# A change to a kernel

A Trainium2 kernel in raw Bass. Each change is traced through the code before it is run; then its result is given, and at the end why.

## The inputs

From the reference program:

~~~python
D_MODEL = 1024
BATCH = 1
SEQ = 256
DEPTH = 1
CHUNK = 64
Q_BLOCK = 128
SB_HEAD_DIM = 64
SB_HEADS = D_MODEL // 128
SB_WIDTH = SB_HEADS * SB_HEAD_DIM
SSM_WIDTH = D_MODEL // 2
SSM_GROUP = 16
SSM_GROUPS = SSM_WIDTH // SSM_GROUP
SSM_STATE = 64
N_MEM = 256
XA_HEADS = 4
XA_HEAD_DIM = D_MODEL // XA_HEADS
D_FF = 11 * D_MODEL // 4
CONV_WIDTH = 3
RMS_EPS = 1e-6
IN_WIDTH = 3 * SB_WIDTH + SSM_WIDTH + 2 * D_MODEL
DEPTH_2 = 2
GRID_W = 64
CTX_LEN = 256
N_MIXERS = 2
N_HEADS = 8
HEAD_DIM = D_MODEL // N_HEADS
N_GROUPS = 4
EXPERTS_PER_GROUP = 8
N_EXPERTS = N_GROUPS * EXPERTS_PER_GROUP
TOP_K = 2
D_EXPERT = D_MODEL // 2
MOE_BLOCK = 128
N_MOD = 6
EPS = 1e-6
_drawn_inputs = setup_inputs
def setup_inputs(seed=0):
    out = dict(first_inputs(seed))
    for name, value in second_inputs(seed + 1).items():
        if name != "x":
            out[name + "_2"] = value
    return out
def setup_inputs(seed=0):
    import zlib
    import numpy as np
    out = dict(_drawn_inputs(seed))
    spreads = {}
    factors = {'b_gate': 8.0,
     'ssm_a_re': 8.0,
     'ssm_b_re': 3.762,
     'ssm_b_im': 3.493,
     'ssm_c_re': 3.444,
     'ssm_c_im': 3.526,
     'ssm_b_glu': 8.0,
     'ffn_conv_b': 6.322,
     'ctx_2': 3.96,
     'c_ctx_2': 5.771,
     'ada_b_2': 2.747,
     'norm_mix_2': 3.159,
     'norm_ffn_2': 3.941,
     'onorm_a_2': 8.0}
    for name, (base, spread) in spreads.items():
        noise = np.random.default_rng([zlib.crc32(name.encode()), seed]).standard_normal(out[name].shape)
        drawn = base * np.exp(spread * noise) if base else spread * noise
        out[name] = jnp.asarray(drawn.astype(out[name].dtype))
    for name, factor in factors.items():
        out[name] = (out[name] * factor).astype(out[name].dtype)
    return out
~~~

## The kernel

This version passes the check below. Parts that the changes do not touch are left out, as marked.

~~~python
from contextlib import ExitStack
import concourse.bass as bass
from concourse import mybir
from concourse.alu_op_type import AluOpType as ALU
F32 = mybir.dt.float32
U32 = mybir.dt.uint32
I32 = mybir.dt.int32
ACT = mybir.ActivationFunctionType
AX = mybir.AxisListType
P = 128
T = 256
TT = T // P
D = 1024
KC = D // P
# ... lines 15 to 27 left out
FC = D_FF // P
NH = 8
N_EXP, N_GRP, E_GRP = 32, 4, 8
D_EXP = 512
GRID_W = 64
# ... lines 33 to 38 stand in the diff
    def tick(self):
        self.count += self.step
        return self.step
    def at(self, k):
        return self.base + self.step * k
class Kit:
    def __init__(self, nc, ctx, io):
        self.nc, self.ctx, self.io = nc, ctx, io
        self.counters, self.names = {}, {}
        self.tiles, self.issued, self.used = [], 0, 0
        self.slots = RING + EXTRA
        self.landed = [ctx.enter_context(nc.semaphore(f"slot{i}_landed")) for i in range(self.slots)]
        self.queued, self.latest = [0] * self.slots, [-1] * self.slots
        self.slot, self.before, self.first_expert_tile = [], [], {}
# ... lines 53 to 55 left out
        self.own = {n: Counter(ctx.enter_context(nc.semaphore(f"{n}_own_step"))) for n in ("dve", "act", "pool")}
        self.ring = [self.sb(f"ring{i}", [P, SLOT]) for i in range(RING)] + [None] * EXTRA
    def unique(self, name):
        n = self.names[name] = self.names.get(name, 0) + 1
        return name if n == 1 else f"{name}_{n}"
    def sb(self, name, shape, dt=F32, ctx=None):
        return (ctx or self.ctx).enter_context(self.nc.sbuf_tensor(self.unique(name), shape, dt))
# ... lines 63 to 68 stand in the diff
    def stage(self):
        for s in self.counters.values():
            s.base = s.count
        return ExitStack()
# ... lines 73 to 88 left out
    def issue(self, sp, done, until=None):
# ... lines 90 to 111 left out
def queue_columns(K, w, n_total, n=512):
# ... lines 113 to 115 left out
    io = K.io
# ... lines 117 to 137 left out
def stage_setup(K):
    nc, io = K.nc, K.io
    rows = vector_rows(K)
    n_rows = sum(a.shape[0] for _, a in rows)
    n_tiles = -(-n_rows // P)
    K.cols, pieces, at = {}, [], 0
    for name, a in rows:
        K.cols[name] = at
# ... lines 146 to 150 left out
    K.params = K.sb("params", [P, n_tiles * P])
    K.ident = K.sb("ident", [P, P])
    K.ones = K.sb("ones", [P, P])
    K.incl = K.sb("incl", [P, 2, P])
    K.after = K.sb("after", [P, P])
    K.xT = K.sb("xT", [P, KC, T])
    K.hT = K.sb("hT", [P, KC, T])
    K.rstd = K.sb("rstd", [P, T])
    K.epsb = K.sb("epsb", [P, 1])
    K.mods = [K.sb(f"mods{l}", [P, 2, 6 * KC]) for l in range(2)]
    K.gains = [K.sb(f"gains{l}", [P, 2, 2, KC]) for l in range(2)]
    loads, x_loads, made = K.counter("setup_loads", 16), K.counter("setup_x", 16), K.counter("setup_made")
    turned, moved = K.counter("rows_turned"), K.counter("rows_moved")
# ... lines 164 to 166 left out
        ps = K.ps("setup_ps", [P, 2, 512], st)
        block = st.enter_context(nc.Block())
        n_sync = len(pieces) // 2
        @block.sync
        def _(sp):
            sp.dma_start(x_rows[:, :, :], io["x"][0].rearrange("(a p) d -> p a d", p=P)).then_inc(x_loads.sem, x_loads.tick())
            for t, r, n, a in pieces[:n_sync]:
                if t == n_tiles - 1:
                    sp.wait_ge(made.sem, made.at(1))
                sp.dma_start(table[r:r + n, t, :], a).then_inc(loads.sem, loads.tick())
            K.issue(sp, 0)
        @block.scalar
        def _(act):
            act.wait_ge(made.sem, made.at(1))
            for t, r, n, a in pieces[n_sync:]:
                act.dma_start(table[r:r + n, t, :], a).then_inc(loads.sem, loads.tick())
# ... lines 183 to 197 left out
        quads = TT * KC // 4
# ... lines 199 to 227 left out
def turn_rows(K, dram, dst, name, rows=None):
    nc = K.nc
    loads, turned, moved = K.counter("rows_landed", 16), K.counter("rows_turned"), K.counter("rows_moved")
# ... lines 231 to 234 left out
        ps = K.ps("rows_ps", [P, 2, 512], st)
        block = st.enter_context(nc.Block())
        if load:
            @block.scalar
            def _(act):
                act.dma_start(rows[:, :, :], dram.rearrange("(a p) d -> p a d", p=P)).then_inc(loads.sem, loads.tick())
# ... lines 241 to 252 left out
        def _(dve):
            for q in range(TT * KC // 4):
                dve.wait_ge(turned.sem, turned.at(q + 1))
                a, c = divmod(4 * q, KC)
                dve.tensor_copy(dst[:, c:c + 4, a * P:(a + 1) * P],
                                         ps[:, q % 2, :].rearrange("p (a n) -> p a n", n=P)).then_inc(moved.sem, moved.tick())
def stage_norm(K, src, dst, gain, shift=None, residual=None, post=None):
    nc = K.nc
    squared, summed, rooted, normed = (K.counter(n) for n in ("norm_squared", "norm_summed", "norm_rooted", "norm_scaled"))
    own = K.own["dve"]
    halves = 2
    with K.stage() as st:
        sq = dst if residual is None and src is not dst else K.sb("norm_sq", [P, KC, T], ctx=st)
        tmp = dst if residual is None else sq
        ss = K.ps("norm_ss", [P, 512], st)
        block = st.enter_context(nc.Block())
# ... lines 269 to 281 left out
        def _(pe):
            for c in range(KC):
                if c % n == 0:
                    pe.wait_ge(squared.sem, squared.at(c // n + 1))
                mm = pe.matmul(ss[:, 0:T], K.ones[:, :], sq[:, c, :], start=c == 0, stop=c == KC - 1)
            mm.then_inc(summed.sem, summed.tick())
        @block.vector
        def _(dve):
            dve.wait_ge(rooted.sem, rooted.at(1))
            dve.reciprocal(K.rstd[:, :], K.rstd[:, :]).then_inc(own.sem, own.tick())
            dve.wait_ge(own.sem, own.count)
            for c in range(KC):
                dve.scalar_tensor_tensor(out=tmp[:, c, :], in0=src[:, c, :], scalar=gain(c), in1=K.rstd[:, :],
                                                   op0=ALU.mult, op1=ALU.mult).then_inc(normed.sem, normed.tick())
        if residual is not None:
            @block.gpsimd
            def _(pool):
                for c in range(KC):
                    pool.wait_ge(normed.sem, normed.at(c + 1))
                    pool.tensor_tensor(dst[:, c, :], tmp[:, c, :], residual[:, c, :], ALU.add)
def linear_stage(K, src, n_chunks, evac, kc=KC, per_tile=4, n=T, beside=None, token_major=()):
    nc = K.nc
    full, free = K.products, K.counter("linear_free")
# ... lines 305 to 308 left out
        ps = K.ps("linear_ps", [P, banks, 512], st)
        pe_steps, act_steps, programs = beside(st) if beside else ({}, {}, None)
        block = st.enter_context(nc.Block())
# ... lines 312 to 335 left out
        def _(act):
            q = 0
            for t in range(tiles):
                if t in act_steps:
                    act_steps[t](act)
                for j in range(TT if t in token_major else min(per_tile, n_chunks - t * per_tile)):
                    act.wait_ge(full.sem, full.at(q + 1))
                    evac(act, t, j, ps[:, q % banks, 0:512 if t in token_major else n]).then_inc(free.sem, free.tick())
                    q += 1
        @block.sync
        def _(sp):
            K.issue(sp, g0 + tiles)
    K.used = g0 + tiles
# ... lines 349 to 353 left out
    scores, scaled, size, soft, masked, sums, arg, weights, causal, mixed, stored = (K.counter(x) for x in names)
# ... lines 355 to 366 left out
        block = st.enter_context(nc.Block())
# ... lines 368 to 466 left out
        def _(sp):
            K.issue(sp, K.used)
def exact_exp(K, dve, out, x, k, r, two_k):
    own = K.own["dve"]
# ... lines 471 to 492 left out
    io = K.io
    loads = K.counter("ssm_loads", 16)
    made, turned, moved, angle, waved = (K.counter(x) for x in ("ssm_made", "rows_turned", "rows_moved", "ssm_angle", "ssm_waved"))
# ... lines 496 to 505 left out
    ps = K.ps("ssm_ps", [P, 3, 512], st)
# ... lines 507 to 528 left out
        act.activation(v(CO), v(PC), ACT.Sin, scale=turn).then_inc(angle.sem, angle.tick())
        act.activation(v(SI), v(PH), ACT.Sin, scale=turn).then_inc(angle.sem, angle.tick())
# ... lines 531 to 678 left out
    drive, spun, scanned, back, y_full, y_skip, y_out, spread = (K.counter(x) for x in
        ("ssm_drive", "ssm_spun", "ssm_scanned", "ssm_back", "ssm_y_full", "ssm_y_skip", "ssm_y_out", "ssm_spread"))
# ... lines 681 to 689 left out
        silued, cleared = K.counter("ada_silued"), K.counter("ada_cleared")
        block = st.enter_context(nc.Block())
# ... lines 692 to 783 left out
        def _(sp):
            K.issue(sp, K.used)
def stage_glu(K, yT, oT):
    gated = K.counter("glu_gated")
# ... lines 788 to 793 left out
        def _(dve):
            for j in range(4):
                dve.wait_ge(free.sem, free.at(j + 1))
                dve.tensor_tensor(oT[:, j, :], yT[:, j, :], sig[:, j, :], ALU.mult).then_inc(gated.sem, gated.tick())
    linear_stage(K, yT, 4, evac, kc=4, beside=lambda st: ({}, {}, programs))
def stage_merge(K, o_attn, o_ssm, gates, dst):
    nc = K.nc
    full, took = K.products, K.counter("merge_took")
# ... lines 802 to 804 left out
        ps = K.ps("merge_ps", [P, 4, 512], st)
        block = st.enter_context(nc.Block())
# ... lines 807 to 820 left out
        def _(dve):
            own = K.own["dve"]
            for c in range(KC):
                dve.wait_ge(full.sem, full.at(c + 1))
                dve.tensor_tensor(tmp[:, c % 2, :, :], ps[:, c % 4, :].rearrange("p (j t) -> p j t", j=2),
                                          gates[:, c:c + KC + 1:KC, :], ALU.mult).then_inc(took.sem, took.tick())
                dve.wait_ge(took.sem, took.at(c + 1))
                dve.tensor_tensor(dst[:, c, :], tmp[:, c % 2, 0, :], tmp[:, c % 2, 1, :], ALU.add)
        @block.sync
        def _(sp):
            K.issue(sp, g0 + 2)
    K.used = g0 + 2
# ... lines 833 to 837 left out
    scores, peak, probs, normed, turned, moved, mixed, stored = (K.counter(x) for x in (
        "xa_scores", "xa_peak", "xa_probs", "xa_normed", "rows_turned", "rows_moved", "xa_mixed", "xa_stored"))
# ... lines 840 to 844 left out
        s_ps = K.ps("xa_s", [P, 2, 512], st)
        t_ps = K.ps("xa_t", [P, 2, 512], st)
        o_ps = K.ps("xa_o", [P, 2, 512], st)
        block = st.enter_context(nc.Block())
# ... lines 849 to 912 left out
    full, base, conved, gelued, made = K.products, K.counter("conv_base"), K.counter("conv_done"), K.counter("ffn_gelued"), K.counter("ffn_made")
# ... lines 914 to 916 left out
        ps = K.ps("ffn_ps", [P, 4, 512], st)
        block = st.enter_context(nc.Block())
# ... lines 919 to 960 left out
        def _(pool):
            for c in range(FC):
                pool.wait_ge(gelued.sem, gelued.at(c + 1))
                pool.tensor_tensor(hid[:, c, :], cv[:, c % 2, 0, :], cv[:, c % 2, 1, :], ALU.mult).then_inc(made.sem, made.tick())
        @block.sync
        def _(sp):
            K.issue(sp, g0 + FC // per)
    K.used = g0 + FC // per
def stage_ffn_down(K, hid, dst, extra):
    nc = K.nc
    full, taken = K.products, K.counter("down_taken")
# ... lines 972 to 974 left out
        ps = K.ps("down_ps", [P, KC, 512], st)
        block = st.enter_context(nc.Block())
# ... lines 977 to 987 left out
        def _(act):
            act.wait_ge(full.sem, full.at(FC))
            for c in range(KC):
                act.activation(dst[:, c, :], ps[:, c, 0:T], ACT.Copy).then_inc(taken.sem, taken.tick())
        extra(block)
        @block.sync
        def _(sp):
            K.issue(sp, g0 + tiles)
    K.used = g0 + tiles
def copy_to(dst):
    return lambda act, t, j, ps: act.activation(dst[:, 4 * t + j, :], ps, ACT.Copy)
def queue_first_block(K):
    io = K.io
# ... lines 1001 to 1019 left out
    gain = lambda name: (lambda c: K.col(name, c))
    with ExitStack() as K.part:
        proj = K.sb("proj", [P, 32, T], ctx=K.part)
# ... lines 1023 to 1038 left out
            K.ada["ps"], K.ada["t_ps"] = K.ps("ada_ps", [P, 512], K.part), K.ps("ada_t", [P, 512], K.part)
# ... lines 1040 to 1045 left out
        linear_stage(K, K.hT, KC, copy_to(proj), beside=lambda st: ({}, {}, ada_finish(K)))
# ... lines 1047 to 1049 left out
        kT = K.sb("xa_kT", [P, KC, T], ctx=K.part)
        v = K.sb("xa_v", [P, TT, D], ctx=K.part)
        qT = K.sb("xa_qT", [P, KC, T], ctx=K.part)
# ... lines 1053 to 1062 left out
def first_block_ffn(K, extra):
    gain = lambda name: (lambda c: K.col(name, c))
# ... lines 1065 to 1071 left out
    K.ada = {"row": K.sb("ada_row", [P, 2, 512], ctx=K.part), "c": K.sb("ada_c", [P, KC, 32], ctx=K.part),
             "parts": K.sb("ada_parts", [P, 2], ctx=K.part)}
def ada_beside(K, first, n):
    full, free, turned = K.products, K.counter("ada_free"), K.counter("ada_turned")
    row, c, parts, ps, t_ps = (K.ada[x] for x in ("row", "c", "parts", "ps", "t_ps"))
    g0 = K.used
    K.used = g0 + n
# ... lines 1079 to 1102 left out
def ada_conditions(K, dve, act):
    silued, cleared = K.counter("ada_silued"), K.counter("ada_cleared")
# ... lines 1105 to 1113 left out
def ada_finish(K):
    added = K.counter("ada_added")
    t_ps = K.ada["t_ps"]
    def programs(block):
        @block.vector
        def _(dve):
            for l in range(2):
                b0 = K.cols[f"ada_b{l}"]
                for v in range(2):
                    at = 2 * 4 * ADA * l + v
                    dve.tensor_tensor(K.mods[l][:, v, :], t_ps[:, at:at + 2 * 4 * ADA - 1:2], K.params[:, b0:b0 + 6 * KC],
                                      ALU.add).then_inc(added.sem, added.tick())
            dve.wait_ge(added.sem, added.at(4))
            for l in range(2):
                for v in range(2):
                    for i, (name, scale) in enumerate(((f"norm_mix{l}", 1), (f"norm_ffn{l}", 4))):
                        g = K.cols[name]
# ... lines 1131 to 1144 stand in the diff
        "norm_squared", "norm_summed", "norm_rooted", "hn_spread", "norm_scaled", "hn_done"))
    inverted = K.counter("hn_inverted")
    with K.stage() as st:
        sq = K.sb("hn_sq", [P, 2, n], ctx=st)
        r = K.sb("hn_r", [NH, n], ctx=st)
        ps = K.ps("hn_ps", [P, 3, 512], st)
        block = st.enter_context(nc.Block())
        @block.scalar
        def _(act):
            for h in range(NH):
                if h >= 2:
                    act.wait_ge(summed.sem, summed.at(h - 1))
                act.activation(sq[:, h % 2, :], t[:, h, 0:n], ACT.Square, scale=eps_scale ** 0.5).then_inc(squared.sem, squared.tick())
            act.wait_ge(summed.sem, summed.at(NH if eps is None else NH + 1))
            act.activation(r[:, :], ps[0:NH, 0, 0:n], ACT.Sqrt,
                           bias=K.epsb[0:NH, :] if eps is None else 0.0).then_inc(rooted.sem, rooted.tick())
# ... lines 1161 to 1178 left out
        def _(dve):
            dve.wait_ge(rooted.sem, rooted.at(1))
            dve.reciprocal(r[:, :], r[:, :]).then_inc(inverted.sem, inverted.tick())
            for h in range(NH):
                dve.wait_ge(spread.sem, spread.at(h + 1))
                dve.scalar_tensor_tensor(out=t[:, h, 0:n], in0=t[:, h, 0:n],
                                                   scalar=scale if gain is None else gain, in1=ps[:, 1 + h % 2, 0:n],
                                                   op0=ALU.mult, op1=ALU.mult).then_inc(scaled.sem, scaled.tick())
        if refill:
            @block.sync
            def _(sp):
                K.issue(sp, K.used)
        if times is not None:
            @block.gpsimd
            def _(pool):
                for h in range(NH):
                    pool.wait_ge(scaled.sem, scaled.at(h + 1))
                    pool.tensor_tensor(t[:, h, 0:n], t[:, h, 0:n], times[:, h, 0:n], ALU.mult).then_inc(done.sem, done.tick())
def delta_setup(K, S):
    loads, made = K.counter("delta_loads", 16), K.counter("delta_made")
    io = K.io
# ... lines 1200 to 1205 left out
                pool.dma_start(S["rows"][:, i, :], io[n].rearrange("a d h -> a (d h)").broadcast_to([P, 2 * NH])).then_inc(loads.sem, loads.tick())
# ... lines 1207 to 1222 left out
BLK = 32
# ... lines 1224 to 1257 left out
    quads = [slice(BLK * b, BLK * b + BLK) for b in range(4)]
# ... lines 1259 to 1263 left out
                act.wait_ge(dl["sized"].sem, dl["sized"].at(2 * NH))
                if g:
                    act.wait_ge(dl["spread"].sem, dl["spread"].at(4 * g))
# ... lines 1267 to 1282 left out
                act.activation(XT[g][r, :, r], mixed_tiles[r], ACT.Copy).then_inc(dl["spread"].sem, dl["spread"].tick())
# ... lines 1284 to 1583 left out
        def _(sp):
            K.issue(sp, g0 + 8, until=g0 + 8)
# ... lines 1586 to 1619 left out
def stage_delta(K, S, qT, kT, v):
# ... lines 1621 to 1626 left out
    with K.stage() as st:
# ... lines 1628 to 1653 left out
        def _(sp):
            K.issue(sp, K.used, until=K.used + 1)
# ... lines 1656 to 1741 left out
        def _(pool):
            own = K.own["pool"]
            pool.memset(T1[:, :, :, :, :], 0.0).then_inc(own.sem, own.tick())
            pool.wait_ge(own.sem, own.count)
            pool.memset(XT[1][:, :, :], 0.0).then_inc(dl["cleared"].sem, dl["cleared"].tick())
        @block.scalar
        def _(act):
            act.wait_ge(K.own["pool"].sem, K.own["pool"].count)
            for what, h, k in delta_schedule():
# ... lines 1751 to 1764 left out
                elif what == "join" and k == 0:
# ... lines 1766 to 1769 left out
                    act.activation(XN[quad(2), 1, :, quad(3)], near_ps(1)[quad(2), :, :], ACT.Copy,
                                   scale=-1.0).then_inc(dl["low1"].sem, dl["low1"].tick())
# ... lines 1772 to 1789 left out
        def _(dve):
            for what, h, k in delta_schedule():
# ... lines 1792 to 1797 left out
                elif what == "join" and k == 0:
                    dve.wait_ge(dl["uv"].sem, dl["uv"].at(4 * h + 1))
                    for i in range(2):
                        rows, cols = quad(2 * i), quad(2 * i + 1)
# ... lines 1802 to 1824 left out
def stage_grid_conv(K, proj, dst):
    made, conved = K.counter("gc_made"), K.counter("conv_done")
    with K.stage() as st:
# ... lines 1828 to 1830 left out
        def _(pool):
            for c in range(KC):
                pool.tensor_tensor(proj[:, 2 * KC + c, :], proj[:, KC + c, :], proj[:, 2 * KC + c, :], ALU.mult).then_inc(made.sem, made.tick())
        @block.vector
        def _(dve):
            own = K.own["dve"]
            for c in range(KC):
# ... lines 1838 to 1845 left out
                    parts = ((0, o[:, GRID_W:], u[:, :-GRID_W]), (2, o[:, :-GRID_W], u[:, GRID_W:]))
                for tap, to, of in parts:
                    dve.scalar_tensor_tensor(out=to, in0=of, scalar=K.col(f"conv_b{tap}", c), in1=to,
# ... lines 1849 to 1862 stand in the diff
        idx = K.sb("rt_idx", [P, TT, 2, 8], U32, ctx=st)
        idf = K.sb("rt_idf", [P, TT, 2, 8], ctx=st)
        sel = K.sb("rt_sel", [P, TT, 8], ctx=st)
        ex = K.sb("rt_ex", [P, TT, 8], ctx=st)
        wt = K.sb("rt_wt", [P, TT, 2, N_EXP], ctx=st)
# ... lines 1868 to 1897 stand in the diff
            pe.matmul(c_ps[:, N_EXP:2 * N_EXP], K.ones[:, :], hot[:, 0, 2, :], start=False, stop=True)
            pe.matmul(c_ps[:, 2 * N_EXP:3 * N_EXP], K.ones[:, :], hot[:, 0, 2, :], start=True, stop=False)
            pe.matmul(c_ps[:, 2 * N_EXP:3 * N_EXP], K.ones[:, :], hot[:, 1, 2, :], start=False,
# ... lines 1901 to 1911 stand in the diff
            act.wait_ge(tops.sem, tops.at(2))
            for t in range(TT):
                act.activation(ex[:, t, 5:6], top[:, t, 1, 1:2], ACT.Exp, bias=sel[:, t, 5:6]).then_inc(exps.sem, exps.tick())
# ... lines 1915 to 1983 stand in the diff
    for p in range(N_EXP // 2):
        for n, rows in (("w1_2", KC), ("w3_2", KC), ("w2_2", D_EXP // P)):
            for e in (2 * p, 2 * p + 1):
                at = len(K.tiles) - K.first_expert_tile[l] if p or n != "w1_2" or e else 0
# ... lines 1988 to 1997 left out
def routing(K, part):
    R = {n: K.sb("route_" + n, [P, TT, N_EXP + 2], ctx=part) for n in ("place", "weight", "left")}
# ... lines 2000 to 2002 left out
def stage_experts(K, l, R, gate):
    nc = K.nc
    fc, H, pairs = D_EXP // P, SLOTS, N_EXP // 2
    full = K.products
# ... lines 2007 to 2013 left out
    with K.stage() as st:
# ... lines 2015 to 2033 left out
        def _(pool):
            pool.iota(iota[:, :], pattern=[[1, H]], base=0, channel_multiplier=0,
                      allow_small_or_imprecise_dtypes=True).then_inc(made.sem, made.tick())
# ... lines 2037 to 2131 left out
        def _(dve):
# ... lines 2133 to 2154 left out
            for p in range(pairs):
                dve.wait_ge(silued.sem, silued.at(p + 1))
                dve.wait_ge(full.sem, step(p, UP3))
                dve.tensor_tensor(hid[:, :].rearrange("s (k q) -> s k q", k=fc), sil[:, :].rearrange("s (q k) -> s k q", k=fc),
                                  u[:, 1, :].rearrange("s (q k) -> s k q", k=fc), ALU.mult).then_inc(hidden.sem, hidden.tick())
# ... lines 2160 to 2166 left out
                dve.wait_ge(full.sem, step(p, Y1))
                dve.tensor_copy(ys[:, p % 2, 512:1024], u[:, 1, :]).then_inc(y1_moved.sem, y1_moved.tick())
            for c in range(KC):
                dve.wait_ge(added.sem, added.at(c // 2 + 1))
                dve.scalar_tensor_tensor(out=K.xT[:, c, :], in0=yT[:, c // 2, c % 2, :], scalar=gate(c), in1=K.xT[:, c, :],
                                         op0=ALU.mult, op1=ALU.add)
        @block.sync
# ... lines 2174 to 2184 stand in the diff
        w3 = K.sb("lf_w3", [P, KC, D_EXP], ctx=st)
        w2 = K.sb("lf_w2", [P, fc, D], ctx=st)
        dg = K.sb("lf_diag", [P, TT, P], ctx=st)
# ... lines 2188 to 2194 left out
        block = st.enter_context(nc.Block())
        @block.sync
        def _(sp):
            left = sp.value_load(R["any_left"][0:1, 0:1], min_val=0, max_val=1)
# ... lines 2199 to 2211 stand in the diff
                with pe.Fori(0, N_EXP) as e:
                    pe.wait_ge(diag, e + 1)
                    pe.matmul(w_ps[:, 0:T], K.ones[:, :], dg[:, :, :].rearrange("p t n -> p (t n)"), start=True, stop=True).then_inc(spread, 1)
                    pe.wait_ge(loads, e * 48 + 48)
                    for f in range(fc):
                        if f >= 2:
                            pe.wait_ge(hidden, e * fc + (f - 1))
# ... lines 2219 to 2222 left out
                        mm.then_inc(gate_up, 1)
                    pe.wait_ge(hidden, e * fc + fc)
                    for f in range(fc):
                        for c in range(KC):
                            mm = pe.matmul(y[:, c // 2, (c % 2) * T:(c % 2 + 1) * T], w2[:, f, c * P:(c + 1) * P], hid[:, f, :],
                                           start=False, stop=False, skip_group_check=True)
                    mm.then_inc(y_done, 1)
        @block.scalar
# ... lines 2231 to 2236 stand in the diff
                        act.wait_ge(gate_up, e * fc + (f + 1))
                        act.activation(sil[:, :], gu[:, f % 2, 0:T], ACT.Silu).then_inc(silued, 1)
        @block.vector
        def _(dve):
            left = dve.value_load(R["any_left"][0:1, 0:1], min_val=0, max_val=1)
            with dve.If(left > 0):
                dve.memset(zero[:, :], 0.0).then_inc(gated, 1)
                with dve.Fori(0, N_EXP) as e:
                    dve.wait_ge(y_done, e + 1)
                    for t in range(TT):
                        ins = dve.tensor_scalar(dg[:, t, :], K.ident[:, :], R["left"][:, t, bass.ds(e, 1)], None, ALU.mult)
                    ins.then_inc(diag, 1)
                    dve.wait_ge(spread, e + 1)
                    dve.tensor_copy(wb[:, :], w_ps[:, 0:T]).then_inc(weights, 1)
# ... lines 2251 to 2260 left out
def stage_output(K, src, out):
    nc = K.nc
    turned, moved, written = K.counter("rows_turned"), K.counter("rows_moved"), K.counter("out_written", 16)
    with K.stage() as st:
        rows = K.sb("out_rows", [P, TT, D], ctx=st)
        ps = K.ps("out_ps", [P, 2, 512], st)
        block = st.enter_context(nc.Block())
        quads = TT * KC // 4
        @block.tensor
        def _(pe):
            for q in range(quads):
                if q >= 2:
                    pe.wait_ge(moved.sem, moved.at(q - 1))
                a, c = divmod(4 * q, KC)
                for j in range(4):
                    mm = pe.transpose(ps[:, q % 2, j * P:(j + 1) * P], src[:, c + j, a * P:(a + 1) * P], K.ident[:, :])
                mm.then_inc(turned.sem, turned.tick())
        @block.vector
        def _(dve):
            for q in range(quads):
                dve.wait_ge(turned.sem, turned.at(q + 1))
                a, c = divmod(4 * q, KC)
                dve.tensor_copy(rows[:, a, c * P:(c + 4) * P], ps[:, q % 2, :]).then_inc(moved.sem, moved.tick())
        @block.sync
        def _(sp):
            for a in range(TT):
                sp.wait_ge(moved.sem, moved.at(2 * (a + 1)))
                sp.dma_start(out[0, a * P:(a + 1) * P, :], rows[:, a, :]).then_inc(written.sem, written.tick())
            sp.wait_ge(written.sem, written.at(TT))
# ... lines 2290 to 2300 left out
def second_block(K):
    mod = lambda l, v, i: (lambda c: K.mods[l][:, v, i * KC + c:i * KC + c + 1])
    gain = lambda l, v, i: (lambda c: K.gains[l][:, v, i, c:c + 1])
    K.routers = K.sb("routers", [P, 2, KC, N_GRP + N_EXP])
    with ExitStack() as part:
        kT = K.sb("dn_kT", [P, NH, 2 * T], ctx=part)
        v = K.sb("dn_v", [P, NH, 2 * T], ctx=part)
        qT = K.sb("dn_qT", [P, NH, T], ctx=part)
# ... lines 2309 to 2317 left out
        with ExitStack() as K.part:
# ... lines 2319 to 2325 left out
            with ExitStack() as front:
                src = K.sb("dn_src", [P, KC, 2 * T], ctx=front)
                turn_rows(K, None, kT[:, :, 0:T], "ctx", rows=S["context"])
                stage_norm(K, kT[:, :, 0:T], src[:, :, T:2 * T], gain(0, 1, 0), shift=mod(0, 1, 0))
                stage_norm(K, K.xT, src[:, :, 0:T], gain(0, 0, 0), shift=mod(0, 0, 0))
                S["Y"] = K.ps("dn_Y", [P, BLK, BLK], K.part)[:, :, :]
# ... lines 2332 to 2358 stand in the diff
        K = Kit(nc, ctx, io)
        queue_first_block(K)
        queue_second_block(K)
# ... lines 2362 to 2388 left out
~~~

## The check

Each version is built for the chip and then run in the instruction-level simulator with its race detector on. The run must end, and the outputs must be finite and agree with the reference within bounds. A version can fail by a data race, a semaphore race, a deadlock, NaN or inf, wrong values, a read of memory that it has not written, or a refusal by the build. The simulator fills memory that was never written with NaN and refuses most reads of bytes that still belong to an earlier tile. The race detector takes semaphore waits and drains, with what follows from them, as order. Queue order serves between TensorE's matmuls and transposes, except in the row-tile case below; on another engine it does not order a compute instruction's write after an earlier compute instruction's read, whatever the distance. It also counts as data races, when nothing orders them, two engines on one PSUM bank and 32-partition quadrant, reads included; two matmuls from different row tiles of one tiling mode into one bank and quadrant; and two Pool instructions in which different Q7 cores both read or both write the same 16 partitions, the cores being counted from each operand's start partition. A wait on an engine's compute instruction covers its earlier compute instructions. Most reads of SBUF or PSUM bytes last written under another tensor's name are refused, padding included.

## Change 1, to the kernel above

~~~diff
--- before.py
+++ after.py
@@ -33,6 +33,10 @@
 SLOTS = 64
 ADA = 12
 ADA_SCAN = 16
+SHARED = {"dl_squared": "squared", "norm_squared": "squared", "dl_sized": "summed", "norm_summed": "summed",
+          "dl_scaled": "scaled", "norm_scaled": "scaled", "merge_took": "taken", "down_taken": "taken", "dg_took": "taken",
+          "rt_made": "made", "gc_made": "made", "ex_made": "made", "ex_silued": "activated", "ffn_gelued": "activated",
+          "ex_added": "added", "ada_added": "added", "rt_full": "logits", "dg_full": "logits"}
 class Counter:
     def __init__(self, sem, step=1):
         self.sem, self.step, self.count, self.base = sem, step, 0, 0
@@ -63,6 +67,7 @@
     def ps(self, name, shape, ctx, dt=F32):
         return ctx.enter_context(self.nc.psum_tensor(self.unique(name), shape, dt))
     def counter(self, name, step=1):
+        name = SHARED.get(name, name)
         if name not in self.counters:
             self.counters[name] = Counter(self.ctx.enter_context(self.nc.semaphore(name)), step)
         return self.counters[name]
@@ -1131,14 +1136,6 @@
                         dve.scalar_tensor_tensor(out=K.gains[l][:, v, i, :], in0=K.mods[l][:, v, scale * KC:(scale + 1) * KC],
                                                  scalar=1.0, in1=K.params[:, g:g + KC], op0=ALU.add, op1=ALU.mult)
     return programs
-def stage_add_gated(K, y, gate):
-    with K.stage() as st:
-        block = st.enter_context(K.nc.Block())
-        @block.vector
-        def _(dve):
-            for c in range(KC):
-                dve.scalar_tensor_tensor(out=K.xT[:, c, :], in0=y[:, c, 0:T], scalar=gate(c), in1=K.xT[:, c, :],
-                                         op0=ALU.mult, op1=ALU.add)
 def stage_head_norm(K, S, t, n, scale, eps_scale=1.0, gain=None, times=None, refill=False, eps=None):
     nc = K.nc
     squared, summed, rooted, spread, scaled, done = (K.counter(x) for x in (
@@ -1849,14 +1846,24 @@
                                                       op0=ALU.mult, op1=ALU.add).then_inc(own.sem, own.tick())
                     dve.wait_ge(own.sem, own.count)
                 dve.tensor_tensor(dst[:, c, :], cv[:, c, :], proj[:, c, :], ALU.mult)
-def stage_router(K, l, hT, R):
+def stage_moe_head(K, l, y, gate, gain, shift, R):
     nc = K.nc
-    full, tops, size, exps, chosen, counted, made = (K.counter(x) for x in (
-        "rt_full", "rt_tops", "rt_size", "rt_exps", "rt_chosen", "rt_counted", "rt_made"))
+    added, squared, scaled, weighed, full, sized, rooted, inverted, biased, moved_bias, rowed, shifted = (K.counter(x) for x in (
+        "ada_added", "norm_squared", "norm_scaled", "rt_weighed", "rt_full", "norm_summed", "norm_rooted", "hn_inverted",
+        "rt_biased", "rt_bias_moved", "rt_rowed", "rt_shifted"))
+    tops, size, exps, chosen, counted, made = (K.counter(x) for x in (
+        "rt_tops", "rt_size", "rt_exps", "rt_chosen", "rt_counted", "rt_made"))
     turned, moved = K.counter("rows_turned"), K.counter("rows_moved")
     NG = N_GRP + N_EXP
     with K.stage() as st:
         rw = K.routers[:, l]
+        rg = K.sb("rt_rg", [P, KC, NG], ctx=st)
+        gx = K.sb("rt_gx", [P, KC, T], ctx=st)
+        sq = K.sb("rt_sq", [P, KC, T], ctx=st)
+        srow = K.sb("rt_srow", [P, D], ctx=st)
+        root = K.sb("rt_root", [P, TT], ctx=st)
+        bias = K.sb("rt_bias", [P, NG], ctx=st)
+        lgt = K.sb("rt_lgt", [P, TT, NG], ctx=st)
         lg = K.sb("rt_lg", [P, TT, 8], ctx=st)
         le = K.sb("rt_le", [P, TT, N_EXP], ctx=st)
         top = K.sb("rt_top", [P, TT, 2, 8], ctx=st)
@@ -1868,30 +1875,63 @@
         iota = K.sb("rt_iota", [P, N_EXP], ctx=st)
         hot = K.sb("rt_hot", [P, TT, 3, N_EXP], ctx=st)
         l_ps = K.ps("rt_ps", [P, 512], st)
+        b_ps = K.ps("rt_bias_ps", [P, 512], st)
+        n_ps = K.ps("rt_sizes", [P, 512], st)
         c_ps = K.ps("rt_counts", [P, 512], st)
+        s_ps = K.ps("rt_srow_ps", [P, 2, 512], st)
         t_ps = K.ps("rt_turn", [P, 2, 512], st)
         block = st.enter_context(nc.Block())
+        quads = [divmod(4 * q, KC) for q in range(TT * KC // 4)]
+        def by_row(rows, c):
+            return rows.rearrange("t (k q) -> t k q", k=KC)[:, :, c * P // KC:(c + 4) * P // KC]
+        @block.sync
+        def _(sp):
+            K.issue(sp, K.used)
         @block.gpsimd
         def _(pool):
+            for k in range(KC):
+                pool.tensor_scalar(rg[:, k, :], rw[:, k, :], gain(k), None, ALU.mult).then_inc(weighed.sem, weighed.tick())
             pool.memset(lg[:, :, :], -BIG).then_inc(made.sem, made.tick())
             pool.memset(R["place"][:, :, N_EXP:], -1.0).then_inc(made.sem, made.tick())
             pool.memset(R["weight"][:, :, N_EXP:], 0.0).then_inc(made.sem, made.tick())
             pool.iota(iota[:, :], pattern=[[1, N_EXP]], base=0, channel_multiplier=0,
                               allow_small_or_imprecise_dtypes=True).then_inc(made.sem, made.tick())
+            for t in range(TT):
+                pool.wait_ge(moved.sem, moved.at(2 * (t + 1)))
+                pool.wait_ge(rowed.sem, rowed.at(2))
+                pool.tensor_tensor(R["tokens"][:, t, :], R["tokens"][:, t, :], srow[:, :], ALU.add).then_inc(shifted.sem, shifted.tick())
         @block.tensor
         def _(pe):
+            for k in range(KC):
+                mm = pe.matmul(b_ps[:, 0:NG], shift(k).broadcast_to([P, P]), rw[:, k, :], start=k == 0, stop=k == KC - 1)
+            mm.then_inc(biased.sem, biased.tick())
             for t in range(TT):
                 for k in range(KC):
-                    mm = pe.matmul(l_ps[:, t * NG:(t + 1) * NG], hT[:, k, t * P:(t + 1) * P], rw[:, k, :],
+                    if t == 0:
+                        pe.wait_ge(weighed.sem, weighed.at(k + 1))
+                        pe.wait_ge(added.sem, added.at(k + 1))
+                    mm = pe.matmul(l_ps[:, t * NG:(t + 1) * NG], K.xT[:, k, t * P:(t + 1) * P], rg[:, k, :],
                                    start=k == 0, stop=k == KC - 1)
             mm.then_inc(full.sem, full.tick())
-            for q in range(TT * KC // 4):
+            for t in range(TT):
+                for k in range(KC):
+                    if t == 0 and k % 2 == 0:
+                        pe.wait_ge(squared.sem, squared.at(k // 2 + 1))
+                    mm = pe.matmul(n_ps[:, t:t + 1], sq[:, k, t * P:(t + 1) * P], K.ones[:, 0:1], start=k == 0, stop=k == KC - 1)
+            mm.then_inc(sized.sem, sized.tick())
+            for q, (a, c) in enumerate(quads):
                 if q >= 2:
                     pe.wait_ge(moved.sem, moved.at(q - 1))
-                a, c = divmod(4 * q, KC)
+                if a == 0:
+                    pe.wait_ge(scaled.sem, scaled.at(c + 4))
                 for j in range(4):
-                    mm = pe.transpose(t_ps[:, q % 2, j * P:(j + 1) * P], hT[:, c + j, a * P:(a + 1) * P], K.ident[:, :])
+                    mm = pe.transpose(t_ps[:, q % 2, j * P:(j + 1) * P], gx[:, c + j, a * P:(a + 1) * P], K.ident[:, :])
                 mm.then_inc(turned.sem, turned.tick())
+                if q < 2:
+                    for j in range(4):
+                        mm = pe.matmul(s_ps[:, q, j * P:(j + 1) * P], shift(4 * q + j).broadcast_to([P, P]), K.ident[:, :],
+                                       start=True, stop=True)
+                    mm.then_inc(moved_bias.sem, moved_bias.tick())
             pe.wait_ge(chosen.sem, chosen.at(1))
             pe.matmul(c_ps[:, 0:N_EXP], K.incl[:, 0, :], hot[:, 0, 2, :], start=True, stop=True)
             pe.matmul(c_ps[:, N_EXP:2 * N_EXP], K.incl[:, 0, :], hot[:, 1, 2, :], start=True, stop=False)
@@ -1901,11 +1941,26 @@
                       stop=True).then_inc(counted.sem, counted.tick())
         @block.scalar
         def _(act):
-            for q in range(TT * KC // 4):
+            for i in range(KC // 2):
+                act.wait_ge(added.sem, added.at(2 * i + 2))
+                act.activation(sq[:, 2 * i:2 * i + 2, :], K.xT[:, 2 * i:2 * i + 2, :], ACT.Square,
+                               scale=D ** -0.5).then_inc(squared.sem, squared.tick())
+            act.wait_ge(biased.sem, biased.at(1))
+            act.activation(bias[:, :], b_ps[:, 0:NG], ACT.Copy).then_inc(rowed.sem, rowed.tick())
+            act.wait_ge(sized.sem, sized.at(1))
+            act.activation(root[:, :], n_ps[:, 0:TT], ACT.Sqrt, bias=K.epsb[:, :]).then_inc(rooted.sem, rooted.tick())
+            for k in range(KC):
+                act.activation(gx[:, k, :], K.xT[:, k, :], ACT.Copy, scale=gain(k)).then_inc(scaled.sem, scaled.tick())
+            for q, (a, c) in enumerate(quads):
                 act.wait_ge(turned.sem, turned.at(q + 1))
-                a, c = divmod(4 * q, KC)
-                by_row = R["tokens"][:, a, :].rearrange("t (k q) -> t k q", k=KC)[:, :, c * P // KC:(c + 4) * P // KC]
-                act.activation(by_row, t_ps[:, q % 2, :].rearrange("t (q k) -> t k q", k=KC), ACT.Copy).then_inc(moved.sem, moved.tick())
+                if q == 0:
+                    act.wait_ge(inverted.sem, inverted.at(1))
+                act.activation(by_row(R["tokens"][:, a, :], c), t_ps[:, q % 2, :].rearrange("t (q k) -> t k q", k=KC), ACT.Copy,
+                               scale=root[:, a:a + 1]).then_inc(moved.sem, moved.tick())
+                if q < 2:
+                    act.wait_ge(moved_bias.sem, moved_bias.at(q + 1))
+                    act.activation(by_row(srow[:, :], c), s_ps[:, q, :].rearrange("t (q k) -> t k q", k=KC),
+                                   ACT.Copy).then_inc(rowed.sem, rowed.tick())
             act.wait_ge(tops.sem, tops.at(1))
             for t in range(TT):
                 act.activation(ex[:, t, 0:N_GRP], lg[:, t, 0:N_GRP], ACT.Exp, bias=sel[:, t, 4:5], accum_out=ex[:, t, 4:5]).then_inc(size.sem, size.tick())
@@ -1915,69 +1970,83 @@
         @block.vector
         def _(dve):
             own = K.own["dve"]
+            for c in range(KC):
+                dve.scalar_tensor_tensor(out=K.xT[:, c, :], in0=y[:, c, 0:T], scalar=gate(c), in1=K.xT[:, c, :],
+                                         op0=ALU.mult, op1=ALU.add).then_inc(added.sem, added.tick())
             dve.wait_ge(made.sem, made.at(4))
+            dve.wait_ge(rooted.sem, rooted.at(1))
+            dve.reciprocal(root[:, :], root[:, :]).then_inc(inverted.sem, inverted.tick())
+            dve.wait_ge(inverted.sem, inverted.at(1))
             dve.wait_ge(full.sem, full.at(1))
-            logits = l_ps[:, 0:TT * NG].rearrange("p (t n) -> p t n", t=TT)
-            dve.tensor_copy(lg[:, :, 0:N_GRP], logits[:, :, 0:N_GRP]).then_inc(own.sem, own.tick())
+            dve.wait_ge(rowed.sem, rowed.at(1))
+            for t in range(TT):
+                dve.scalar_tensor_tensor(out=lgt[:, t, :], in0=l_ps[:, t * NG:(t + 1) * NG], scalar=root[:, t:t + 1],
+                                         in1=bias[:, :], op0=ALU.mult, op1=ALU.add).then_inc(own.sem, own.tick())
+            dve.wait_ge(own.sem, own.count)
+            dve.tensor_copy(lg[:, :, 0:N_GRP], lgt[:, :, 0:N_GRP]).then_inc(own.sem, own.tick())
             dve.wait_ge(own.sem, own.count)
             for t in range(TT):
                 dve.max(top[:, t, 0, :], lg[:, t, :]).then_inc(own.sem, own.tick())
-                dve.wait_ge(own.sem, own.count)
+            dve.wait_ge(own.sem, own.count)
+            for t in range(TT):
                 dve.max_index(idx[:, t, 0, :], top[:, t, 0, :], lg[:, t, :]).then_inc(own.sem, own.tick())
-                dve.wait_ge(own.sem, own.count)
+            dve.tensor_scalar(sel[:, :, 4:5], top[:, :, 0, 0:1], -1.0, None, ALU.mult).then_inc(tops.sem, tops.tick())
+            dve.wait_ge(own.sem, own.count)
             dve.tensor_copy(idf[:, :, 0, :], idx[:, :, 0, :]).then_inc(own.sem, own.tick())
             dve.wait_ge(own.sem, own.count)
-            dve.tensor_scalar(sel[:, :, 4:5], top[:, :, 0, 0:1], -1.0, None, ALU.mult).then_inc(tops.sem, tops.tick())
             for t in range(TT):
                 dve.tensor_scalar(sel[:, t, 0:N_GRP], iota[:, 0:N_GRP], idf[:, t, 0, 0:1], None, ALU.is_equal).then_inc(own.sem, own.tick())
-                dve.wait_ge(own.sem, own.count)
+            dve.wait_ge(own.sem, own.count)
             dve.tensor_scalar(sel[:, :, 0:N_GRP], sel[:, :, 0:N_GRP], -1.0, BIG, ALU.add, ALU.mult).then_inc(own.sem, own.tick())
             dve.wait_ge(own.sem, own.count)
             for t in range(TT):
                 dve.tensor_tensor(le[:, t, :].rearrange("p (g e) -> p g e", g=N_GRP),
-                                           logits[:, t, N_GRP:NG].rearrange("p (g e) -> p g e", g=N_GRP),
+                                           lgt[:, t, N_GRP:NG].rearrange("p (g e) -> p g e", g=N_GRP),
                                            sel[:, t, 0:N_GRP].unsqueeze(2).broadcast_to([P, N_GRP, E_GRP]), ALU.add).then_inc(own.sem, own.tick())
-                dve.wait_ge(own.sem, own.count)
+            dve.wait_ge(own.sem, own.count)
+            for t in range(TT):
                 dve.max(top[:, t, 1, :], le[:, t, :]).then_inc(own.sem, own.tick())
-                dve.wait_ge(own.sem, own.count)
+            dve.wait_ge(own.sem, own.count)
+            for t in range(TT):
                 dve.max_index(idx[:, t, 1, :], top[:, t, 1, :], le[:, t, :]).then_inc(own.sem, own.tick())
-                dve.wait_ge(own.sem, own.count)
+            dve.tensor_scalar(sel[:, :, 5:6], top[:, :, 1, 0:1], -1.0, None, ALU.mult).then_inc(tops.sem, tops.tick())
+            dve.wait_ge(own.sem, own.count)
             dve.tensor_copy(idf[:, :, 1, :], idx[:, :, 1, :]).then_inc(own.sem, own.tick())
-            dve.wait_ge(own.sem, own.count)
-            dve.tensor_scalar(sel[:, :, 5:6], top[:, :, 1, 0:1], -1.0, None, ALU.mult).then_inc(tops.sem, tops.tick())
-            dve.wait_ge(exps.sem, exps.at(2))
-            dve.tensor_scalar(ex[:, :, 6:7], ex[:, :, 5:6], 1.0, None, ALU.add).then_inc(own.sem, own.tick())
-            dve.wait_ge(own.sem, own.count)
-            dve.tensor_tensor(ex[:, :, 6:7], ex[:, :, 6:7], ex[:, :, 4:5], ALU.mult).then_inc(own.sem, own.tick())
-            dve.wait_ge(own.sem, own.count)
-            dve.reciprocal(ex[:, :, 6:7], ex[:, :, 6:7]).then_inc(own.sem, own.tick())
-            dve.wait_ge(own.sem, own.count)
-            dve.tensor_tensor(ex[:, :, 7:8], ex[:, :, 6:7], ex[:, :, 5:6], ALU.mult).then_inc(own.sem, own.tick())
             dve.wait_ge(own.sem, own.count)
             for t in range(TT):
                 for j in range(2):
                     dve.tensor_scalar(hot[:, t, j, :], iota[:, :], idf[:, t, 1, j:j + 1], None,
                                       ALU.is_equal).then_inc(own.sem, own.tick())
-                    dve.wait_ge(own.sem, own.count)
+            dve.wait_ge(own.sem, own.count)
+            dve.tensor_tensor(hot[:, :, 2, :], hot[:, :, 0, :], hot[:, :, 1, :], ALU.add).then_inc(chosen.sem, chosen.tick())
+            dve.wait_ge(exps.sem, exps.at(2))
+            dve.wait_ge(size.sem, size.at(2))
+            dve.tensor_scalar(ex[:, :, 6:7], ex[:, :, 5:6], 1.0, None, ALU.add).then_inc(own.sem, own.tick())
+            dve.wait_ge(own.sem, own.count)
+            dve.tensor_tensor(ex[:, :, 6:7], ex[:, :, 6:7], ex[:, :, 4:5], ALU.mult).then_inc(own.sem, own.tick())
+            dve.wait_ge(own.sem, own.count)
+            dve.reciprocal(ex[:, :, 6:7], ex[:, :, 6:7]).then_inc(own.sem, own.tick())
+            dve.wait_ge(own.sem, own.count)
+            dve.tensor_tensor(ex[:, :, 7:8], ex[:, :, 6:7], ex[:, :, 5:6], ALU.mult).then_inc(own.sem, own.tick())
+            dve.wait_ge(own.sem, own.count)
+            for t in range(TT):
+                for j in range(2):
                     dve.tensor_scalar(wt[:, t, j, :], hot[:, t, j, :], ex[:, t, 6 + j:7 + j], None,
                                       ALU.mult).then_inc(own.sem, own.tick())
-                    dve.wait_ge(own.sem, own.count)
-            dve.tensor_tensor(hot[:, :, 2, :], hot[:, :, 0, :], hot[:, :, 1, :], ALU.add).then_inc(chosen.sem, chosen.tick())
+            dve.wait_ge(own.sem, own.count)
             dve.wait_ge(chosen.sem, chosen.at(1))
             dve.tensor_tensor(R["weight"][:, :, 0:N_EXP], wt[:, :, 0, :], wt[:, :, 1, :], ALU.add).then_inc(own.sem, own.tick())
-            dve.wait_ge(own.sem, own.count)
             dve.wait_ge(counted.sem, counted.at(1))
             places = c_ps[:, 0:2 * N_EXP].rearrange("p (t e) -> p t e", t=TT)
             dve.tensor_tensor(R["place"][:, :, 0:N_EXP], places, hot[:, :, 2, :], ALU.mult).then_inc(own.sem, own.tick())
+            dve.tensor_reduce(sel[:, 0, 6:7], c_ps[:, 2 * N_EXP:3 * N_EXP], AX.X, ALU.max).then_inc(own.sem, own.tick())
             dve.wait_ge(own.sem, own.count)
             dve.tensor_scalar(R["place"][:, :, 0:N_EXP], R["place"][:, :, 0:N_EXP], -1.0, None, ALU.add).then_inc(own.sem, own.tick())
+            dve.tensor_scalar(R["any_left"][:, :], sel[:, 0, 6:7], float(SLOTS), None, ALU.is_gt).then_inc(own.sem, own.tick())
             dve.wait_ge(own.sem, own.count)
             dve.tensor_scalar(R["left"][:, :, 0:N_EXP], R["place"][:, :, 0:N_EXP], float(SLOTS), None, ALU.is_ge).then_inc(own.sem, own.tick())
             dve.wait_ge(own.sem, own.count)
             dve.tensor_tensor(R["left"][:, :, 0:N_EXP], R["left"][:, :, 0:N_EXP], R["weight"][:, :, 0:N_EXP], ALU.mult).then_inc(own.sem, own.tick())
-            dve.tensor_reduce(sel[:, 0, 6:7], c_ps[:, 2 * N_EXP:3 * N_EXP], AX.X, ALU.max).then_inc(own.sem, own.tick())
-            dve.wait_ge(own.sem, own.count)
-            dve.tensor_scalar(R["any_left"][:, :], sel[:, 0, 6:7], float(SLOTS), None, ALU.is_gt).then_inc(own.sem, own.tick())
             dve.wait_ge(own.sem, own.count)
 def queue_experts(K, l):
     io = K.io
@@ -2174,11 +2243,12 @@
         def _(sp):
             K.issue(sp, g0 + 6 * pairs)
     K.used = g0 + 6 * pairs
-def stage_experts_left(K, l, hT, R, gate):
+def stage_experts_left(K, l, R, gate):
     nc, io = K.nc, K.io
     fc = D_EXP // P
-    names = ("loads", "diag", "spread", "weights", "gate_up", "silued", "gated", "hidden", "y")
-    loads, diag, spread, weights, gate_up, silued, gated, hidden, y_done = (
+    names = ("loads", "diag", "spread", "weights", "gate_up", "silued", "gated", "hidden", "y", "turned", "moved")
+    hT = K.hT
+    loads, diag, spread, weights, gate_up, silued, gated, hidden, y_done, turned, moved = (
         K.ctx.enter_context(nc.semaphore(f"left{l}_{n}")) for n in names)
     with K.stage() as st:
         w1 = K.sb("lf_w1", [P, KC, D_EXP], ctx=st)
@@ -2199,13 +2269,20 @@
             with sp.If(left > 0):
                 with sp.Fori(0, N_EXP) as e:
                     sp.wait_ge(y_done, e + 1)
-                    for w, name, k in ((w1, "w1_2", KC), (w3, "w3_2", KC), (w2, "w2_2", fc)):
-                        sp.dma_start(w[:, :, :], io[name][l][bass.ds(e, 1)].rearrange("a (k p) n -> p (a k) n", p=P)).then_inc(loads, 16)
+                    for w, name in ((w1, "w1_2"), (w3, "w3_2")):
+                        sp.dma_start(w[:, :, :], io[name][l][bass.ds(e, 1)].rearrange("a (p k) n -> p (a k) n", p=P)).then_inc(loads, 16)
+                    sp.dma_start(w2[:, :, :], io["w2_2"][l][bass.ds(e, 1)].rearrange("a (k p) n -> p (a k) n", p=P)).then_inc(loads, 16)
         @block.tensor
         def _(pe):
             left = pe.value_load(R["any_left"][0:1, 0:1], min_val=0, max_val=1)
             with pe.If(left > 0):
+                for b in range(4):
+                    t, c = divmod(4 * b, KC)
+                    for j in range(4):
+                        mm = pe.transpose(y[:, b, j * P:(j + 1) * P], R["tokens"][:, t, (c + j) * P:(c + j + 1) * P], K.ident[:, :])
+                    mm.then_inc(turned, 1)
                 pe.wait_ge(gated, 1)
+                pe.wait_ge(moved, 4)
                 for b in range(4):
                     mm = pe.matmul(y[:, b, :], zero[:, 0:P], zero[:, :], start=True, stop=False, skip_group_check=True)
                 mm.then_inc(y_done, 1)
@@ -2231,6 +2308,10 @@
         def _(act):
             left = act.value_load(R["any_left"][0:1, 0:1], min_val=0, max_val=1)
             with act.If(left > 0):
+                for b in range(4):
+                    t, c = divmod(4 * b, KC)
+                    act.wait_ge(turned, b + 1)
+                    act.activation(hT[:, c:c + 4, t * P:(t + 1) * P], y[:, b, :].rearrange("p (k n) -> p k n", k=4), ACT.Copy).then_inc(moved, 1)
                 with act.Fori(0, N_EXP) as e:
                     for f in range(fc):
                         act.wait_ge(gated, e * fc + (f + 1))
@@ -2332,27 +2413,23 @@
                 stage_delta_front(K, S, src, kT, v, qT, K.hT)
             stage_delta(K, S, qT, kT, v)
         stage_head_norm(K, S, qT, T, 1.0, eps_scale=1.0 / P, gain=K.col("onorm"), times=K.hT, refill=True, eps=S["eps"])
-        linear_stage(K, qT, KC, copy_to(kT[:, :, 0:T]))
-        stage_add_gated(K, kT, mod(0, 0, 2))
+        linear_stage(K, qT, KC, copy_to(K.hT))
     with ExitStack() as part:
         R = routing(K, part)
-        stage_norm(K, K.xT, K.hT, gain(0, 0, 1), shift=mod(0, 0, 3))
-        stage_router(K, 0, K.hT, R)
+        stage_moe_head(K, 0, K.hT, mod(0, 0, 2), gain(0, 0, 1), mod(0, 0, 3), R)
         stage_experts(K, 0, R, mod(0, 0, 5))
-        stage_experts_left(K, 0, K.hT, R, mod(0, 0, 5))
-    with ExitStack() as part:
-        proj = K.sb("sc_proj", [P, 3 * KC, T], ctx=part)
-        stage_norm(K, K.xT, K.hT, gain(1, 0, 0), shift=mod(1, 0, 0))
-        linear_stage(K, K.hT, 3 * KC, copy_to(proj))
-        stage_grid_conv(K, proj, K.hT)
-        linear_stage(K, K.hT, KC, copy_to(proj))
-        stage_add_gated(K, proj, mod(1, 0, 2))
+        stage_experts_left(K, 0, R, mod(0, 0, 5))
     with ExitStack() as part:
         R = routing(K, part)
-        stage_norm(K, K.xT, K.hT, gain(1, 0, 1), shift=mod(1, 0, 3))
-        stage_router(K, 1, K.hT, R)
+        with ExitStack() as conv:
+            proj = K.sb("sc_proj", [P, 3 * KC, T], ctx=conv)
+            stage_norm(K, K.xT, K.hT, gain(1, 0, 0), shift=mod(1, 0, 0))
+            linear_stage(K, K.hT, 3 * KC, copy_to(proj))
+            stage_grid_conv(K, proj, K.hT)
+            linear_stage(K, K.hT, KC, copy_to(proj))
+            stage_moe_head(K, 1, proj, mod(1, 0, 2), gain(1, 0, 1), mod(1, 0, 3), R)
         stage_experts(K, 1, R, mod(1, 0, 5))
-        stage_experts_left(K, 1, K.hT, R, mod(1, 0, 5))
+        stage_experts_left(K, 1, R, mod(1, 0, 5))
     stage_norm(K, K.xT, K.hT, lambda c: K.col("final", c))
 def two_blocks(nc, io, out):
     with ExitStack() as ctx:
~~~

### Trace

1. Hunks in order.
 - `SHARED` and `counter`: eighteen semaphore names fold into eight.
 - `stage_add_gated` is removed.
 - `stage_router` becomes `stage_moe_head`. New SBUF: `rg`, `gx`, `sq`, `srow`, `root`, `bias`, `lgt`. New PSUM: `b_ps`, `n_ps`, `s_ps`. New semaphores: `rt_weighed`, `rt_biased`, `rt_bias_moved`, `rt_rowed`, `rt_shifted`. New programs on SP, Pool, PE, ACT and DVE.
 - The DVE part loses several own-waits and moves some lines.
 - `stage_experts_left` drops the `hT` argument, rebuilds `K.hT` from `R["tokens"]`, and loads w1/w3 in `(p k)` row order.
 - `second_block`: the merged calls, `linear_stage` into `K.hT`, and `routing` moved outside `conv`.

2. Do two folded names meet in one stage? `stage_moe_head` takes added, squared, scaled, logits, summed and made, each once. `stage_experts` takes made, activated and added. All folded counters seen have step 1, and `K.stage()` sets `s.base = s.count`, so `at(k)` restarts per stage. The left-out delta stages cannot be checked for a clash. Semaphore number: ten are saved by folding; five `rt_` and four `left{l}_` are added. The total does not grow.

3. PSUM: `l_ps` 1, `b_ps` 1, `n_ps` 1, `c_ps` 1, `s_ps` 2, `t_ps` 2, so 8 of 8 banks. `S["Y"]` is on `K.part`, which closes before the stage. It fits.

4. Mathematics of the fold. `b_ps` has `shift(k)` broadcast as the stationary operand, so each row is the sum of shift times `rw`. `l_ps` is x times gain times router, and `lgt` = `l_ps`*root + bias. `n_ps[:, t:t+1]` sums `sq` with scale D^-0.5 squared, giving the mean square per token. `Sqrt` with `K.epsb`, then the reciprocal, gives rstd by token. This is the norm moved after the matmul; the values agree.

5. Early ordering. DVE increments `added` at each chunk; PE at t=0, k=0 waits weighed 1 and added 1; at k=7 it waits 8 and 8; t=1 follows in order. ACT at i=0 waits added 2, at i=3 waits added 8, so the later `gx` reads of `K.xT` are covered. The `reciprocal` waits rooted 1, and ACT at q=0 waits inverted 1 before using `root` as scale. DVE waits `rowed.at(1)` for `bias`, which is the first rowed increment on ACT. These close.

6. Transposes. `quads` = (0,0), (0,4), (1,0), (1,4). PE q=0 waits scaled 4, q=1 waits scaled 8; q=2 waits moved 1 and q=3 waits moved 2 before reusing `t_ps` banks 0 and 1. `s_ps` banks 0 and 1 are each written once, by four non-accumulating matmuls. `by_row` gives [128, 8, 64] on both sides. No fault.

7. Pool's addition of the shift. The lines are `pool.wait_ge(moved.sem, moved.at(2 * (t + 1)))`, `pool.wait_ge(rowed.sem, rowed.at(2))`, then a `tensor_tensor` reading all of `srow[:, :]`, 1024 columns. Which increments make rowed 2? ACT in order:
 - the `bias` copy: rowed 1;
 - q=0: tokens copy, moved 1; `srow` at c=0, columns k*128+0..63: rowed 2;
 - q=1: tokens copy, moved 2; `srow` at c=4, columns k*128+64..127: rowed 3.
 For t=0, Pool goes on at moved 2 and rowed 2. Both hold once ACT has finished the q=1 tokens copy, before the second `srow` copy. Is that copy ordered by anything else? It waits only `moved_bias.at(2)`, from PE, and Pool does not wait on anything after it. No line orders the write of the second half before Pool's read at t=0. At t=1, moved 4 comes after rowed 3, so that trip is covered.

8. Does the schedule hide it? PE needs scaled 8 for q=1, and its `s_ps` matmuls follow directly, so by the time ACT has done q=0's two copies `moved_bias` is probably 2. ACT then begins the second `srow` copy just as the moved 2 increment releases Pool, whose earlier work is long done. The two run side by side on the same bytes. Even where ACT happened to finish first, for these two instructions the detector counts only waits and drains, with what follows from them. `srow` is a fresh tensor of this stage, so if Pool's read came wholly first, those columns would be unwritten under this name, which is a G instead.

9. Remaining DVE changes. The batched `max` for t=0,1 is followed by one own-wait before `max_index`; `idf`, `sel`, `le`, `hot`, `ex` and `wt` each have an own-wait between write and read. `ex` 4:5 and 5:6 are covered by `exps.at(2)` and `size.at(2)`. `chosen.at(1)` stands before the place multiply. `any_left` reads `sel[:, 0, 6:7]` after an own-wait. These close.

10. The left experts. `y` bank b gets four transposes and increments turned; ACT waits turned b+1, copies to `hT[:, c:c+4, ...]`, and increments moved. PE waits `moved` 4 before zeroing `y` and before reading `hT`. Tokens column k*128+p holds feature p*8+k, so hT[p,k] pairs with the row order `(p k)` of w1 and w3; w2 stays `(k p)`. Consistent.

11. `second_block`: `copy_to(K.hT)` comes after the head norm read `times=K.hT` in an earlier block, and `y` is [P, KC, T] or the first 8 chunks of `proj`. The space total in layer 1 cannot be formed from the printed lines.

12. Forecast: the only fault found is in step 7, Pool reading the second half of `srow` one increment too early (2 awaited, 3 given). It is unordered on every schedule, already in layer 0. A data race is the likeliest first report; a read of unwritten `srow` columns is the next possibility.

Verdict before the run: it fails with a data race (chance of passing: 4 in 100).

### Result

The version failed with a data race.

~~~text
RaceCondition: Single-core race (core 0)
WRITE(rt_srow) without proper synchronization with prior op READ(rt_srow) which is Pool instruction #233, but this WRITE is only synchronized with Pool instructions through #232.
Prior Instruction I-7969 :  PL TensorTensor wait:S[rt_rowed]>=2 out=[dt.float32@route_tokens_set:[[2048, 128], [1, 1024]]] in=[dt.float32@route_tokens_set:[[2048, 128], [1, 1024]], dt.float32@rt_srow_set:[[1024, 128], [1, 1024]]] op=AluOpType.add  update:S[rt_shifted]++1
Current Instruction I-8099 : ACT Activation wait:S[rt_bias_moved]>=2 out=[dt.float32@rt_srow_set+64:[[1024, 128], [128, 8], [1, 64]]] in=[dt.float32@rt_srow_ps_set+512:[[1024, 128], [1, 8], [8, 64]], 0, 1, 0] func=ActivationFunctionType.Copy  update:S[rt_rowed]++1
~~~

## Trying a fix

Step 7 found this fault. Pool instruction #233 (I-7969) shows its `rt_rowed` >= 2; ACT's I-8099, waiting `rt_bias_moved` >= 2, writes `rt_srow` at offset 64 and supplies the third increment. Pool must await `rowed.at(3)`; the DVE wait `rowed.at(1)` needs only `bias`.

~~~diff
--- before.py
+++ after.py
@@ -1899,5 +1899,5 @@
             for t in range(TT):
                 pool.wait_ge(moved.sem, moved.at(2 * (t + 1)))
-                pool.wait_ge(rowed.sem, rowed.at(2))
+                pool.wait_ge(rowed.sem, rowed.at(3))
                 pool.tensor_tensor(R["tokens"][:, t, :], R["tokens"][:, t, :], srow[:, :], ALU.add).then_inc(shifted.sem, shifted.tick())
         @block.tensor
~~~

Count 3 comes only from the second `srow` copy, so both halves precede Pool's read in either layer. No cycle arises: neither ACT nor PE waits for `shifted` in this stage, and `moved_bias` 2 needs nothing from the delayed additions. No memory is added. The remaining risk is a later fault in unprinted expert code, shared counters or layer 1, which the stopped run may not have reached. Chance of passing: 86 in 100.

The patched version passed the check.

The run confirms that awaiting the third increment closes the race, with no later fault in the check; the patched version was not run on a chip. It cures the fault. "Pool must await `rowed.at(3)`" is too strong: ACT could instead issue each `srow` copy before that trip's tokens copy, so that `moved` 2 follows `rowed` 3.

## Why change 1 failed

The deciding rule comes from the code's counts and the message: a wait orders a read after a write only if its value reaches the increment on that write, or on an instruction ordered after it, such as, for a compute instruction's write, a later compute instruction of the same engine. Before the change the shift entered through `stage_norm`, so the tokens needed no later addition.

The skill's overview says that engines run in parallel and synchronize only through semaphores, so a chip could add stale bytes to half of each feature block of the t=0 tokens.

The trace in hindsight. Step 7 decided it, and its count holds. Step 3's "It fits" is borne out by the patched version, which passed. Step 8's timing was a guess, and its last clause, that a read coming wholly first would be "a G instead", is not borne out: the message records the read before the write and still reports a race, not an unwritten read. The patched version's pass also settles the open space total of step 11 and shows no failing clash of the folded names of step 2; both had rested on left-out lines.

To carry over. When one semaphore counts several kinds of copies on an engine, list its increments in issue order and check that this wait, or another that the consumer passes before it reads, reaches the last copy that writes the bytes it reads or an instruction ordered after that copy, on the first trip as well as later ones.
